# A change to a kernel

A Trainium2 kernel in Tile. Each change is traced through the code before it is run; then its result is given, and at the end why.

## The reference

~~~python
import math
import jax, jax.numpy as jnp
from jax import lax
import numpy as np
D_MODEL = 2048
BATCH = 1
SEQ = 512
DEPTH = 1
SGU_WIDTH = D_MODEL // 2
SGU_CHUNK = 128
SGU_GROUPS = 8
SGU_GROUP_DIM = SGU_WIDTH // SGU_GROUPS
HY_WIDTH = D_MODEL // 2
HY_ORDER = 2
HY_SHORT = 3
HY_EMB = 33
HY_BANDS = (HY_EMB - 1) // 2
HY_FILTER_HIDDEN = 64
HY_DIRS = 2
HY_DECAY_TARGET = 1e-2
HY_FAST_DECAY = 0.3
HY_SLOW_DECAY = 1.5
HY_FILTER_INIT_SCALE = 0.05
N_BRANCHES = 2
D_FF = 4 * D_MODEL
IN_WIDTH = 2 * SGU_WIDTH + (HY_ORDER + 1) * HY_WIDTH + N_BRANCHES * D_MODEL
N_MOD = 6
DEEPNORM_ALPHA = (2.0 * DEPTH) ** 0.25
DEEPNORM_BETA = (8.0 * DEPTH) ** -0.25
LN_EPS = 1e-5
kernel_name = "hybrid_gmlp_hyena_deepnorm_adaln_block"
def layer_norm(x, g, b):
    xf = x.astype(jnp.float32)
    mu = jnp.mean(xf, axis=-1, keepdims=True)
    var = jnp.mean(jnp.square(xf - mu), axis=-1, keepdims=True)
    y = (xf - mu) * lax.rsqrt(var + LN_EPS) * g.astype(jnp.float32) + b.astype(jnp.float32)
    return y.astype(x.dtype)
def spatial_gating(u, v, ln_g, ln_b, w_s, b_s):
    bsz, s, _ = v.shape
    n_chunks = s // SGU_CHUNK
    vn = layer_norm(v, ln_g, ln_b).reshape(bsz, n_chunks, SGU_CHUNK, SGU_GROUPS, SGU_GROUP_DIM)
    mixed = jnp.einsum('gqp,bnpgc->bnqgc', w_s, vn) + b_s.T[None, None, :, :, None]
    return u * mixed.reshape(bsz, s, SGU_WIDTH)
def short_conv(z, w, b):
    s = z.shape[1]
    pad = HY_SHORT // 2
    zp = jnp.pad(z, ((0, 0), (pad, HY_SHORT - 1 - pad), (0, 0)))
    return sum(w[j] * zp[:, j:j + s] for j in range(HY_SHORT)) + b
def hyena_filters(L, w1, b1, w2, b2, freq, w3):
    f32 = jnp.float32
    t = jnp.linspace(0.0, 1.0, L, dtype=f32)[:, None]
    omega = 2.0 * math.pi * jnp.arange(L, dtype=f32)[:, None] / L
    bands = jnp.linspace(1e-4, HY_BANDS - 1, HY_BANDS, dtype=f32)[None, :]
    feats = jnp.concatenate([t, jnp.cos(bands * omega), -jnp.sin(bands * omega)], axis=-1)
    fr = freq.astype(f32)
    h = jnp.sin(fr * (feats @ w1.astype(f32) + b1.astype(f32)))
    h = jnp.sin(fr * (h @ w2.astype(f32) + b2.astype(f32)))
    h = h @ w3.astype(f32)
    min_decay = math.log(HY_DECAY_TARGET) / HY_SLOW_DECAY
    max_decay = math.log(HY_DECAY_TARGET) / HY_FAST_DECAY
    deltas = jnp.abs(jnp.linspace(min_decay, max_decay, HY_WIDTH, dtype=f32))
    window = jnp.exp(-t * deltas)
    return h.reshape(L, HY_DIRS, HY_ORDER, HY_WIDTH) * window[:, None, None, :]
def two_sided_spectrum(h_fwd, h_bwd):
    L, ch = h_fwd.shape
    k = jnp.concatenate([h_fwd.at[0].add(h_bwd[0]), jnp.zeros((1, ch), h_fwd.dtype), h_bwd[:0:-1]], axis=0)
    return jnp.fft.rfft(k, axis=0)
def fft_long_conv(u, k_spec, skip):
    L = u.shape[1]
    uf = u.astype(jnp.float32)
    y = jnp.fft.irfft(jnp.fft.rfft(uf, n=2 * L, axis=1) * k_spec[None], n=2 * L, axis=1)[:, :L]
    return (y + uf * skip.astype(jnp.float32)).astype(u.dtype)
def hyena(z, conv_w, conv_b, w1, b1, w2, b2, freq, w3, skip):
    z = short_conv(z, conv_w, conv_b)
    v, x1, x2 = jnp.split(z, HY_ORDER + 1, axis=-1)
    filt = hyena_filters(z.shape[1], w1, b1, w2, b2, freq, w3)
    y = v
    for n, gate in enumerate((x1, x2)):
        k_spec = two_sided_spectrum(filt[:, 0, n], filt[:, 1, n])
        y = gate * fft_long_conv(y, k_spec, skip[n])
    return y
def setup_inputs(seed: int = 0) -> dict:
    key = jax.random.key(seed)
    keys = iter(jax.random.split(key, 40))
    D = D_MODEL
    L = DEPTH
    def nrm(shape, scale):
        return jax.random.normal(next(keys), shape, jnp.float32) * scale
    return {
        "x": nrm((BATCH, SEQ, D), 1.0),
        "c": nrm((BATCH, D), 1.0),
        "w_ada": nrm((L, D, N_MOD * D), 0.5 * D ** -0.5),
        "b_ada": nrm((L, N_MOD * D), 0.02),
        "w_in": nrm((L, D, IN_WIDTH), D ** -0.5),
        "b_in": nrm((L, IN_WIDTH), 0.02),
        "sgu_ln_g": 1.0 + nrm((L, SGU_WIDTH), 0.05),
        "sgu_ln_b": nrm((L, SGU_WIDTH), 0.02),
        "sgu_w": nrm((L, SGU_GROUPS, SGU_CHUNK, SGU_CHUNK), SGU_CHUNK ** -0.5),
        "sgu_b": 1.0 + nrm((L, SGU_GROUPS, SGU_CHUNK), 0.1),
        "hy_conv_w": nrm((L, HY_SHORT, (HY_ORDER + 1) * HY_WIDTH), HY_SHORT ** -0.5),
        "hy_conv_b": nrm((L, (HY_ORDER + 1) * HY_WIDTH), 0.02),
        "hy_w1": nrm((L, HY_EMB, HY_FILTER_HIDDEN), HY_EMB ** -0.5),
        "hy_b1": nrm((L, HY_FILTER_HIDDEN), 0.1),
        "hy_w2": nrm((L, HY_FILTER_HIDDEN, HY_FILTER_HIDDEN), HY_FILTER_HIDDEN ** -0.5),
        "hy_b2": nrm((L, HY_FILTER_HIDDEN), 0.1),
        "hy_freq": 1.0 + nrm((L, HY_FILTER_HIDDEN), 0.1),
        "hy_w3": nrm((L, HY_FILTER_HIDDEN, HY_DIRS * HY_ORDER * HY_WIDTH), HY_FILTER_INIT_SCALE * HY_FILTER_HIDDEN ** -0.5),
        "hy_skip": nrm((L, HY_ORDER, HY_WIDTH), 0.5),
        "w_branch_a": nrm((L, SGU_WIDTH, D), DEEPNORM_BETA * SGU_WIDTH ** -0.5),
        "w_branch_b": nrm((L, HY_WIDTH, D), DEEPNORM_BETA * HY_WIDTH ** -0.5),
        "w_o": nrm((L, D, D), DEEPNORM_BETA * D ** -0.5),
        "b_o": nrm((L, D), 0.02),
        "ln1_g": 1.0 + nrm((L, D), 0.05),
        "ln1_b": nrm((L, D), 0.02),
        "w_m1": nrm((L, D, D_FF), DEEPNORM_BETA * D ** -0.5),
        "b_m1": nrm((L, D_FF), 0.02),
        "w_m2": nrm((L, D_FF, D), DEEPNORM_BETA * D_FF ** -0.5),
        "b_m2": nrm((L, D), 0.02),
        "ln2_g": 1.0 + nrm((L, D), 0.05),
        "ln2_b": nrm((L, D), 0.02),
    }
def reference(x, c, w_ada, b_ada, w_in, b_in, sgu_ln_g, sgu_ln_b, sgu_w, sgu_b,
              hy_conv_w, hy_conv_b, hy_w1, hy_b1, hy_w2, hy_b2, hy_freq, hy_w3, hy_skip,
              w_branch_a, w_branch_b, w_o, b_o, ln1_g, ln1_b,
              w_m1, b_m1, w_m2, b_m2, ln2_g, ln2_b):
    split_pts = [SGU_WIDTH, 2 * SGU_WIDTH, 2 * SGU_WIDTH + (HY_ORDER + 1) * HY_WIDTH]
    cond = jax.nn.silu(c)
    for l in range(DEPTH):
        mod = (cond @ w_ada[l] + b_ada[l])[:, None, :]
        sh1, sc1, g1, sh2, sc2, g2 = jnp.split(mod, N_MOD, axis=-1)
        h = x * (1.0 + sc1) + sh1
        z = h @ w_in[l] + b_in[l]
        z_u, z_v, z_h, z_g = jnp.split(z, split_pts, axis=-1)
        y_a = spatial_gating(jax.nn.gelu(z_u, approximate=False), jax.nn.gelu(z_v, approximate=False),
                             sgu_ln_g[l], sgu_ln_b[l], sgu_w[l], sgu_b[l]) @ w_branch_a[l]
        y_b = hyena(z_h, hy_conv_w[l], hy_conv_b[l], hy_w1[l], hy_b1[l], hy_w2[l], hy_b2[l],
                    hy_freq[l], hy_w3[l], hy_skip[l]) @ w_branch_b[l]
        gate_a, gate_b = jnp.split(jax.nn.sigmoid(z_g), N_BRANCHES, axis=-1)
        mix = (gate_a * y_a + gate_b * y_b) @ w_o[l] + b_o[l]
        x = layer_norm(DEEPNORM_ALPHA * x + g1 * mix, ln1_g[l], ln1_b[l])
        h = x * (1.0 + sc2) + sh2
        f = jnp.square(jax.nn.relu(h @ w_m1[l] + b_m1[l])) @ w_m2[l] + b_m2[l]
        x = layer_norm(DEEPNORM_ALPHA * x + g2 * f, ln2_g[l], ln2_b[l])
    return x
_drawn_inputs = setup_inputs
def setup_inputs(seed=0):
    import zlib
    import numpy as np
    out = dict(_drawn_inputs(seed))
    spreads = {}
    factors = {'b_ada': 7.731,
     'b_in': 8.0,
     'sgu_ln_g': 64.0,
     'sgu_ln_b': 200.0,
     'sgu_b': 64.0,
     'hy_conv_w': 2.674,
     'hy_conv_b': 8.0,
     'hy_w1': 4.505,
     'hy_b1': 8.0,
     'hy_w2': 3.888,
     'hy_b2': 8.0,
     'hy_freq': 8.0,
     'hy_w3': 3.717,
     'hy_skip': 2.926,
     'b_o': 45.618,
     'ln1_b': 2.839,
     'b_m1': 8.0,
     'b_m2': 8.0,
     'ln2_b': 2.772}
    for name, (base, spread) in spreads.items():
        noise = np.random.default_rng([zlib.crc32(name.encode()), seed]).standard_normal(out[name].shape)
        drawn = base * np.exp(spread * noise) if base else spread * noise
        out[name] = __import__('jax').numpy.asarray(drawn.astype(out[name].dtype))
    for name, factor in factors.items():
        out[name] = (out[name] * factor).astype(out[name].dtype)
    return out
~~~

## The kernel

This version passes the check below. Parts that the changes do not touch are left out, as marked.

~~~python
import math
from contextlib import ExitStack
import numpy as np
import concourse.bass as bass
import concourse.tile as tile
from concourse import mybir
from concourse._compat import with_exitstack
from concourse.masks import make_identity
F32 = mybir.dt.float32
F32R = mybir.dt.float32r
AF = mybir.ActivationFunctionType
OP = mybir.AluOpType
PSUM = bass.MemoryType.PSUM
DRAM = bass.MemoryType.DRAM
P = 128
D = 2048
L = 512
KC = D // P
W = 1024
FF = 8192
SLAB = 8
NSLAB = FF // (SLAB * P)
HID = 64
EMB = 33
# ... lines 25 to 33 left out
def block_kernel(ctx: ExitStack, tc: tile.TileContext, t):
    nc = tc.nc
    const = ctx.enter_context(tc.tile_pool(name="const", bufs=1))
    heap = ctx.enter_context(tc.tile_pool(name="heap", bufs=39))
    actp = ctx.enter_context(tc.tile_pool(name="actp", bufs=KC))
    wts = ctx.enter_context(tc.tile_pool(name="wts", bufs=3))
    small = ctx.enter_context(tc.tile_pool(name="small", bufs=2))
    dram = ctx.enter_context(tc.tile_pool(name="dram", bufs=1, space=DRAM))
    psum = ctx.enter_context(tc.tile_pool(name="psum", bufs=8, space=PSUM))
    ALL = slice(0, L)
    HALVES = slice(0, L // 2), slice(L // 2, L)
    def slot(name, dt=F32):
        return heap.tile([P, 512], dt, name=name, tag="slot")
    def slot_pair(name):
        return slot(name + "h", F32R), slot(name + "l", F32R)
    def act_pair(kc):
        both = actp.tile([P, 1024], F32R, name=f"act{kc}", tag="act")
        return both[:, 0:512], both[:, 512:1024]
    def bank(name):
        return psum.tile([P, 512], F32, name=name, tag="bank")
    def f32(ap):
        return ap.bitcast(F32)
    def load(dst, src):
        nc.sync.dma_start(dst, src)
        return dst
# ... lines 59 to 90 stand in the diff
            if w is None:
                self.done = True
                return
            raw = wts.tile([P, 1024], F32, name="wraw", tag="wraw")
            load(raw, w[cg, kp])
            self.raw.append((raw, (w.name, cg, kp)))
        def take(self, w, cg, kp):
            while self.raw and len(self.ready) <= self.ahead:
                raw, what = self.raw.pop(0)
                hi = wts.tile([P, 1024], F32R, name="whi", tag="whi")
                lo = wts.tile([P, 1024], F32R, name="wlo", tag="wlo")
                split(raw, hi, lo)
                self.ready.append((hi, lo, what))
                self.load()
            hi, lo, what = self.ready.pop(0)
            assert what == (w.name, cg, kp), (what, w.name, cg, kp)
            return hi, lo
    weights = Weights()
    background = []
    def dense_steps(out, w, cg, pairs, act, tok=ALL, by_token=False, stages=None, tail=False):
        n = tok.stop - tok.start
        full = [bank(f"d{i}") for i in range(4)]
        out.extend(b[:, :n] for b in full)
        def products(i, kp, hi, lo):
            for j in range(2):
                kc = 2 * kp + j
                ah, al = act[kc]
                first, last = kc == 0, kc == 2 * pairs - 1
# ... lines 119 to 129 left out
        kept = []
        for kp in range(pairs):
# ... lines 132 to 151 left out
    def dense(*args, **kw):
        out = []
        for _ in dense_steps(out, *args, **kw):
            pass
        return out
# ... lines 157 to 166 left out
    def cload(name, shape):
        return load(const.tile(list(shape), F32, name="c_" + name), t[name])
    hw1 = cload("hw1", (EMB, HID))
    featT = load(slot("featT")[:EMB], t["featT"])
    hcol = cload("hcol", (HID, 3))
    hw2 = cload("hw2", (HID, HID))
    bada = cload("bada", (P, 6, KC))
    cond = const.tile([P, D], F32, name="cond")
    for h in range(4):
        c_ = slice(512 * h, 512 * (h + 1))
# ... lines 177 to 181 left out
    mean4 = const.tile([P, P], F32, name="mean4")
    nc.vector.memset(mean4, 1.0 / 512.0)
    dots = const.tile([P, 6, KC, 2], F32, name="dots")
    mod = const.tile([P, 6, KC], F32, name="mod")
    class Modulation:
        def __init__(self, order, room=lambda: 0):
            self.order, self.raw, self.room = [(m, kc, h) for m, kc in order for h in range(2)], [], room
        def load(self):
            early = sum(r[0] for r in self.raw)
            more = early < min(self.room(), 8)
            if self.order and (more or len(self.raw) - early < 3):
                m, kc, h = self.order.pop(0)
                if more:
                    raw = actp.tile([P, 1024], F32, name="araw", tag="act")
                else:
                    raw = wts.tile([P, 1024], F32, name="araw", tag="araw")
                load(raw, t["ada"][m, kc, h])
                self.raw.append((more, raw, m, kc, h))
        def step(self):
            _, raw, m, kc, h = self.raw.pop(0)
            nc.vector.scalar_tensor_tensor(raw, raw, 1.0, cond[:, 1024 * h:1024 * (h + 1)], op0=OP.mult,
                                           op1=OP.mult, accum_out=dots[:, m, kc, h:h + 1])
            if len(self.raw) < 8:
                self.load()
# ... lines 206 to 212 stand in the diff
        def __init__(self, w, x, hid, out):
            self.out = out[:HID]
            ps = bank("flt")
            nc.tensor.matmul(ps[:HID], w, x, start=True, stop=True)
            nc.scalar.activation(self.out, ps[:HID], AF.Identity, bias=hfb[:, hid:hid + 1], scale=hcol[:, 2:3])
        def finish(self):
            s, k, x = self.out, slot("sine_k")[:HID], slot("sine_x")[:HID]
            nc.vector.tensor_scalar(k, s, 1.0 / TWO_PI, MAGIC, op0=OP.mult, op1=OP.add)
            for c in (C1, C2, C3):
                nc.vector.tensor_scalar(x, k, -MAGIC, -c, op0=OP.add, op1=OP.mult)
                nc.vector.tensor_tensor(s, s, x, op=OP.add)
            nc.vector.tensor_scalar(s, s, math.pi, -math.pi, op0=OP.min, op1=OP.max)
            nc.scalar.activation(s, s, AF.Sin)
            return s
    def table(name, tiles):
        out = [load(slot(name), t[name][i]) for i in range(tiles)]
        def columns(k):
            return out[k // 4][:, k % 4 * P:(k % 4 + 1) * P]
        return columns
    class Forward:
        def __init__(self, src, cs):
            self.src, self.cs = src, cs
        def minus(self, out, a, b):
            if self.cs:
                nc.vector.scalar_tensor_tensor(out, a, -1.0, b, op0=OP.mult, op1=OP.add)
            else:
                nc.vector.tensor_tensor(out, a, b, op=OP.subtract)
        def even(self):
            ee = bank("f_ee")
            nc.tensor.matmul(ee, fc(4 * self.cs), self.src[0], start=True, stop=True)
            self.e0, self.ea = slot("bf_e0"), slot("bf_ea")
            nc.scalar.copy(self.e0, ee)
            self.eo = bank("f_eo")
            nc.tensor.matmul(self.eo, fc(4 * self.cs + 1), self.src[2], start=True, stop=True)
        def odd(self):
            self.o = []
            for cols in ((2, 3), (6, 8)) if self.cs == 0 else ((6, 7), (2, 9)):
                o = bank("f_o")
                for i, k in enumerate(cols):
                    nc.tensor.matmul(o, fc(k), self.src[2 * i + 1], start=(i == 0), stop=(i == 1))
                self.o.append(o)
        def sums(self, tiles):
            nc.vector.tensor_tensor(self.ea, self.e0, self.eo, op=OP.add)
            self.minus(self.e0, self.e0, self.eo)
            for half, e in enumerate((self.ea, self.e0)):
                o = self.o[half]
                nc.vector.tensor_tensor(tiles[half], e, o, op=OP.add)
                self.minus(tiles[2 + half], e, o)
# ... lines 261 to 273 stand in the diff
        def fetch(self, n):
            o, hf, cs = PARTS[n]
            if cs == 0:
                self.w = [slot("w3") for _ in range(2)]
                for d in range(2):
# ... lines 279 to 288 stand in the diff
                nc.gpsimd.tensor_tensor(wf, wf, wb, op=OP.subtract)
            k, w = (HID, self.w[0]) if cs else (HID + 1, self.sum)
            self.src = []
            for cl in range(4):
                ps = bank("flt")
# ... lines 294 to 315 stand in the diff
        hi, lo = act_pair(kc)
        sc, sh = mod[:, 1, kc:kc + 1], mod[:, 0, kc:kc + 1]
        nc.scalar.activation(hi, xt, AF.Identity, bias=sh, scale=sc)
# ... lines 319 to 383 stand in the diff
            n = 8 * which + 4 * hf + i
            z, y = slot("hz"), slot("hy")
            nc.scalar.activation(z, ps[i], AF.Identity, bias=bin_c[:, 16 + n:17 + n], scale=1.0)
            nc.scalar.activation(y, ps[i], AF.Identity, bias=cb[:, n:n + 1], scale=hcw[:, n, 1:2])
            nc.vector.scalar_tensor_tensor(y[:, 1:], z[:, :L - 1], hcw[:, n, 0:1], y[:, 1:],
                                           op0=OP.mult, op1=OP.add)
            nc.vector.scalar_tensor_tensor(y[:, :L - 1], z[:, 1:], hcw[:, n, 2:3], y[:, :L - 1],
# ... lines 391 to 396 stand in the diff
            nc.tensor.transpose(ps[:, i * P:(i + 1) * P], src[i].rearrange("c (p k) -> c k p", k=4)[:, cl, :], ident)
        x = slot("tok")
        nc.scalar.copy(x, ps)
        dst.append(x)
    class Conv:
        def __init__(self, o, hf):
            self.o, self.hf, self.u, self.c, self.s, self.k = o, hf, [], [], [], []
        def odd(self):
            self.fw = [Forward(self.u, cs) for cs in range(2)]
            got = []
            for cs in range(2):
                one, three, x, y = bank("f_1"), bank("f_3"), slot("odd"), slot("odd")
                nc.tensor.matmul(three, fc(4 * cs + 3), self.u[3], start=True, stop=True)
                nc.scalar.copy(x, three)
                nc.tensor.matmul(one, fc(4 * cs + 2), self.u[1], start=True, stop=True)
                nc.vector.tensor_tensor(y, one, x, op=OP.add)
                nc.vector.tensor_tensor(x, one, x, op=OP.subtract)
                got.append((y, x))
            (ca, sb), (sa, cb) = got
            self.fw[0].o, self.fw[1].o = (ca, cb), (sa, sb)
        def even(self, cs):
            fw, out = self.fw[cs], (self.c, self.s)[cs]
            fw.even()
# ... lines 420 to 427 stand in the diff
            ck, sk = self.k[i]
            c_, s_, x = self.c[i], self.s[i], slot("prod")
            nc.vector.tensor_tensor(x, s_, sk, op=OP.mult)
            nc.vector.tensor_tensor(sk, c_, sk, op=OP.mult)
            nc.vector.tensor_tensor(c_, c_, ck, op=OP.mult)
            nc.vector.tensor_tensor(s_, s_, ck, op=OP.mult)
            nc.vector.tensor_tensor(c_, c_, x, op=OP.subtract)
            nc.vector.tensor_tensor(s_, s_, sk, op=OP.add)
        def fold(self, part):
            def both(a, b):
                s = slot("sum")
                nc.vector.tensor_tensor(s, a, b, op=OP.add)
                nc.vector.tensor_tensor(a, a, b, op=OP.subtract)
                return s, a
            if part < 2:
                x = (self.c, self.s)[part]
                a, am = both(x[0], x[2])
                b, bm = both(x[1], x[3])
            if part == 0:
                self.ce, self.co = both(a, b)
                self.ca, self.cb = am, bm
            elif part == 1:
                self.so, self.se = both(am, bm)
                self.sa, self.sb = a, b
            else:
                x1, x3 = both(self.ca, self.sb)
                y1, y3 = both(self.sa, self.cb)
                self.y = (self.ce, self.se), (x1, y1), (self.co, self.so), (x3, y3)
    COLUMN = 0, 2, 1, 3
    def inverse(y, cl, gate, dst):
        ps = bank("inv")
        for cs in range(2):
            nc.tensor.matmul(ps, ic(4 * cs + COLUMN[cl]), y[cl][cs], start=(cs == 0), stop=(cs == 1))
# ... lines 461 to 472 stand in the diff
        bh, bl = slot_pair("B")
        split(gate, bh, bl)
        Bp.append((bh, bl))
    def do(f, *args):
        return lambda: f(*args)
    c1, c2 = [Conv(0, hf) for hf in range(2)], [Conv(1, hf) for hf in range(2)]
    xg = [], []
    def into(conv, src):
        return {1: [do(to_tokens, src, cl, conv.u) for cl in range(2)],
                2: [do(to_tokens, src, cl, conv.u) for cl in range(2, 4)],
                3: [do(conv.odd)], 4: [do(conv.even, 0), do(conv.fetch, 0)], 5: [do(conv.even, 1), do(conv.fetch, 1)],
                6: [do(conv.times, 0), do(conv.fetch, 2)], 7: [do(conv.times, 1), do(conv.fetch, 3)]}
    def between(conv):
        return {0: [do(conv.times, 2)], 1: [do(conv.times, 3)], 2: [do(conv.fold, 0)], 3: [do(conv.fold, 1)],
                4: [do(conv.fold, 2)]}
    def out_of(conv, gate, dst, after):
        return {1: [do(to_tokens, gate, cl, dst) for cl in range(2)],
                2: [do(to_tokens, gate, cl, dst) for cl in range(2, 4)],
                3: [lambda: [inverse(conv.y, cl, dst[cl], got) for cl in (0, 2)]],
                4: [lambda: [inverse(conv.y, cl, dst[cl], got) for cl in (1, 3)], lambda: after.u.extend(dst)],
                6: [do(after.odd)], 7: [do(after.even, 0)]}
    def merged(*parts):
        out = {}
        for p_ in parts:
            for k, v in p_.items():
# ... lines 498 to 523 stand in the diff
        for i in range(4):
            n = 40 + 16 * branch + 4 * cg + i
            s_ = slot("sg")
# ... lines 527 to 535 stand in the diff
            mix.append(sg[i])
    zv = [[None, None] for _ in range(4)]
    mv = const.tile([P, 4, 2], F32, name="mv")
    st = const.tile([P, 4, 2, 6], F32, name="st")
    for hf in range(2):
        bb = load(slot("bvb"), t["b_v"][hf:hf + 1].broadcast_to([P, 512]))
        ps = dense(t["w_in"], 2 + hf, 8, h1, by_token=True)
        for i in range(4):
            zv[i][hf] = slot(f"zv{i}{hf}")
            nc.vector.tensor_tensor(zv[i][hf], ps[i], bb, op=OP.add)
        for i in range(4):
            nc.scalar.activation(zv[i][hf], zv[i][hf], AF.Gelu)
        for i in range(4):
            nc.vector.bn_stats(st[:, i, hf], zv[i][hf])
    def normed():
        for i in range(4):
            nc.vector.bn_aggr(mv[:, i], st[:, i])
        return rstd_of(mv[:, :, 1])
    def norm_rows(hf):
        return [load(slot("sln"), t[n][hf:hf + 1].broadcast_to([P, 512])) for n in ("sgu_g", "sgu_lb")]
    def norm(hf, i):
        (lg, lb), z = ln_rows[hf], zv[i][hf]
        nc.vector.tensor_scalar(z, z, mv[:, i, 0:1], rv[:, i:i + 1], op0=OP.subtract, op1=OP.mult)
# ... lines 559 to 565 left out
        ps = bank("mix")
# ... lines 567 to 573 left out
    mixed = [], []
# ... lines 575 to 577 left out
    stages = {1 + i: [do(norm, 0, i)] for i in range(4)}
    stages.update({5: [do(norm, 1, 0)], 6: [do(norm, 1, 1), do(rows, 0)], 7: [do(norm, 1, 2), do(norm, 1, 3)]})
    sg = gate(0, 0, stages)
    for hf in range(2):
        stages = {k: [do(spatial, k // 3, i, mixed[k // 3]) for i in (2 * (k % 3) - 2, 2 * (k % 3) - 1)]
# ... lines 583 to 585 left out
        ps = dense(t["w_in"], hf, 8, h1, stages=stages)
# ... lines 587 to 598 left out
    for cg in range(4):
        if cg:
            sg = gate(0, cg)
        ps = dense(t["w_a"], cg, 4, Ap,
                   stages={k: [do(parts, 3 * k + j) for j in range(3)] for k in range(4)} if cg == 3 else None)
# ... lines 604 to 610 left out
    for kc in range(12, KC):
        parts(kc)
    class Norm:
# ... lines 614 to 616 left out
        def first(self, chunks):
# ... lines 618 to 626 left out
        def add(self, chunks, fresh=False, tok=ALL):
# ... lines 628 to 638 left out
        def sums(self, tok):
            ps = bank("ln_ps")
            for k, acc in enumerate((self.s, self.s2)):
                for i in range(2):
                    c0 = tok.start + i * P
                    nc.tensor.matmul(ps[:, 2 * k + i:2 * k + i + 1], acc[:, c0:c0 + P], inv_d, start=True, stop=True)
            m = small.tile([P, 4], F32, name="ln_m", tag="ln_m")
            nc.vector.tensor_copy(m, ps[:, 0:4])
            v = small.tile([P, 2], F32, name="ln_v", tag="ln_v")
            nc.vector.tensor_mul(v, m[:, 0:2], m[:, 0:2])
            nc.vector.tensor_tensor(v, m[:, 2:4], v, op=OP.subtract)
            nc.vector.tensor_scalar(v, v, 0.0, None, op0=OP.max)
            r = rstd_of(v)
            nc.vector.scalar_tensor_tensor(m[:, 0:2], m[:, 0:2], -1.0, r, op0=OP.mult, op1=OP.mult)
            self.cols = r, m
# ... lines 654 to 672 left out
    gbo, a2, s2, ag, ab = (lnc[:, i] for i in range(5))
# ... lines 674 to 687 left out
    def add_to(ln, ps, gate_, cg, count, tok=ALL):
# ... lines 689 to 717 left out
    for cg in range(4):
        stages = {2: [do(residual, 4 * cg + i) for i in range(4)]}
# ... lines 720 to 735 left out
    def hidden(ps, n0, f, tok=ALL):
# ... lines 737 to 757 left out
    w1, w2 = t["w_m1"], t["w_m2"]
    n1 = SLAB // 4
    for s in range(NSLAB):
        f = []
        for cg in range(n1):
# ... lines 763 to 768 left out
            else:
                stages = {k: [do(skip_path, 2 * k + j) for j in range(2)] for k in range(8)} if n0 == 4 else None
# ... lines 771 to 776 left out
        for cg in range(3):
            stages = {}
            if cg == 1:
                stages = {2: [do(first_group, ln2)], 3: [(lambda n=n: ln2.shifted(r1[n])) for n in range(4, 8)]}
            if cg == 2:
                stages = {k: [(lambda n=n: ln2.shifted(r1[n])) for n in range(8 + 2 * k, 10 + 2 * k)] for k in range(4)}
            add_to(ln2, dense(w2, 4 * s + cg, SLAB // 2, f, stages=stages), g2, cg, cg > 0)
        add_to(ln2, dense(w2, 4 * s + 3, SLAB // 2, f, HALVES[0], tail=True), g2, 3, True, HALVES[0])
        ps = dense(w2, 4 * s + 3, SLAB // 2, f, HALVES[1], tail=True,
                   stages={1: [do(ln2.sums, HALVES[0])], "tail": [do(ln2.spread, HALVES[0])] + [
# ... lines 787 to 798 left out
def _transforms():
# ... lines 800 to 803 left out
    fwd = np.zeros((3, 128, 512), np.float32)
# ... lines 805 to 810 left out
def _features():
# ... lines 812 to 816 left out
    feats = np.concatenate([tt, np.cos(arg), -np.sin(arg)], axis=-1).astype(f)
    lo, hi = math.log(1e-2) / 1.5, math.log(1e-2) / 0.3
    deltas = np.abs(np.linspace(lo, hi, W)).astype(f)[None, :]
    win = np.exp((-tt * deltas).astype(f)).astype(f)
    return np.ascontiguousarray(feats.T), win
def _blocks(w, pairs_last=True):
    k, n = w.shape
    a = w.reshape(k // 256, 2, 128, n // 512, 512).transpose(3, 0, 2, 1, 4)
    return np.ascontiguousarray(a).reshape(n // 512, k // 256, 128, 1024)
def _layout(x, c, w_ada, b_ada, w_in, b_in, sgu_ln_g, sgu_ln_b, sgu_w, sgu_b,
            hy_conv_w, hy_conv_b, hy_w1, hy_b1, hy_w2, hy_b2, hy_freq, hy_w3, hy_skip,
            w_branch_a, w_branch_b, w_o, b_o, ln1_g, ln1_b,
            w_m1, b_m1, w_m2, b_m2, ln2_g, ln2_b):
    con = np.ascontiguousarray
    col = lambda v: con(v.reshape(-1, 128).T)
    feats, win = _features()
    fwd, inv = _transforms()
# ... lines 834 to 840 stand in the diff
    a["skip"] = con(hy_skip[0].reshape(2, 2, 512))
    a["xT"] = con(x[0].T).reshape(KC, 128, L)
    a["ada"] = con(w_ada[0].T.reshape(6, KC, 128, 2, 1024).transpose(0, 1, 3, 2, 4))
    a["bada"] = con(b_ada[0].reshape(6, KC, 128).transpose(2, 0, 1))
    a["w_in"] = _blocks(w_in[0])
    a["bin"] = col(b_in[0])
    a["b_v"] = con(b_in[0][W:2 * W]).reshape(2, 512)
    cw = np.concatenate([hy_conv_w[0], hy_conv_b[0][None]], axis=0)
    a["hcw"] = con(cw.reshape(4, 24, 128).transpose(2, 1, 0))
    a["sgu_g"], a["sgu_lb"] = con(sgu_ln_g[0]).reshape(2, 512), con(sgu_ln_b[0]).reshape(2, 512)
    a["sgu_w"] = con(sgu_w[0].reshape(2, 4, 128, 128).transpose(0, 3, 1, 2)).reshape(2, 128, 512)
    a["sgu_b"] = con(sgu_b[0]).reshape(2, 512)
    a["w_a"], a["w_b"], a["w_o"] = _blocks(w_branch_a[0]), _blocks(w_branch_b[0]), _blocks(w_o[0])
    vecs = np.stack([b_o[0], ln1_g[0], ln1_b[0], b_m2[0], ln2_g[0], ln2_b[0]])
    a["cols"] = con(vecs.reshape(6, KC, 128).transpose(2, 0, 1))
    a["w_m1"], a["bm1"] = _blocks(w_m1[0]), col(b_m1[0])
    m2 = w_m2[0].reshape(NSLAB, SLAB // 2, 2, 128, 4, 512).transpose(0, 4, 1, 3, 2, 5)
    a["w_m2"] = con(m2).reshape(NSLAB * 4, SLAB // 2, 128, 1024)
# ... lines 859 to 874 left out
~~~

## The check

Each version is built for the chip and then run in the instruction-level simulator with its race detector on. The run must end, and the outputs must be finite and agree with the reference within bounds. A version can fail by a data race, a semaphore race, a deadlock, NaN or inf, wrong values, a read of memory that it has not written, or a refusal by the build. The simulator fills memory that was never written with NaN and refuses most reads of bytes that still belong to an earlier tile. Tile gives a tile its slot at its first write; tiles of one tag take their slots in the order in which the code first writes them, while other ready work may be reordered; a deadlock over slots is found when the kernel is built.

## Change 1, to the kernel above

~~~diff
--- before.py
+++ after.py
@@ -59,32 +59,40 @@
     def split(src, hi, lo):
         nc.scalar.copy(hi, src)
         nc.vector.tensor_tensor(lo, src, f32(hi), op=OP.subtract)
-    def groups():
-        w_in = t["w_in"]
-        for cg in range(4, 10):
-            yield w_in, cg, 8
-        for cg in range(4):
-            yield w_in, 14 + cg, 8
-            yield t["w_b"], cg, 4
-        for cg in (2, 3, 10, 0, 1):
-            yield w_in, cg, 8
-        for cg in range(4):
-            yield t["w_a"], cg, 4
-            if cg < 3:
-                yield w_in, 11 + cg, 8
-        for cg in (0, 1, 2, 3, 3):
-            yield t["w_o"], cg, 8
-        for s in range(NSLAB):
-            n = SLAB // 4
-            if s == 0:
-                yield t["w_m1"], 0, 8
-            for cg in range(n):
-                yield t["w_m1"], s * n + cg, 8
-            for cg in (0, 1, 2, 3) if s < NSLAB - 1 else (0, 1, 2, 3, 3):
-                yield t["w_m2"], s * 4 + cg, SLAB // 2
+    def blocks():
+        w_in, w_o, w1, w2 = t["w_in"], t["w_o"], t["w_m1"], t["w_m2"]
+        for kp in range(8):
+            for cg in (4, 5):
+                yield w_in, cg, kp
+        def groups():
+            for cg in (6, 7, 8, 9, 14):
+                yield w_in, cg
+            for cg in range(4):
+                if cg < 3:
+                    yield w_in, 15 + cg
+                yield t["w_b"], cg
+            for cg in (2, 3, 10, 0, 1):
+                yield w_in, cg
+            for cg in range(4):
+                yield t["w_a"], cg
+                if cg < 3:
+                    yield w_in, 11 + cg
+            for cg in (0, 1, 2, 3, 3):
+                yield w_o, cg
+            for s in range(NSLAB):
+                n = SLAB // 4
+                if s == 0:
+                    yield w1, 0
+                for cg in range(n):
+                    yield w1, s * n + cg
+                for cg in (0, 1, 2, 3) if s < NSLAB - 1 else (0, 1, 2, 3, 3):
+                    yield w2, s * 4 + cg
+        for w, cg in groups():
+            for kp in range(w.shape[1]):
+                yield w, cg, kp
     class Weights:
         def __init__(self):
-            self.blocks = ((w, cg, kp) for w, cg, n in groups() for kp in range(n))
+            self.blocks = blocks()
             self.raw, self.ready, self.ahead, self.done = [], [], 1, False
         def load(self):
             w, cg, kp = next(self.blocks, (None, 0, 0))
@@ -206,7 +214,7 @@
     def mod_sum(m, kc):
         nc.vector.tensor_tensor(mod[:, m, kc], dots[:, m, kc, 0], dots[:, m, kc, 1], op=OP.add)
         nc.vector.tensor_tensor(mod[:, m, kc], mod[:, m, kc], bada[:, m, kc], op=OP.add)
-    spec = dram.tile([2, 4, 2, P, 512], F32, name="spec")
+    spec = dram.tile([2, 2, 4, 2, P, 512], F32, name="spec")
     hfb = const.tile([HID, 2], F32, name="hfb")
     nc.vector.tensor_scalar(hfb, hcol[:, 0:2], hcol[:, 2:3], None, op0=OP.mult)
     class Sine:
@@ -261,13 +269,13 @@
     PARTS = [(o, hf, cs) for o, hf in ((1, 1), (1, 0), (0, 0), (0, 1)) for cs in range(2)]
     class Filters:
         def __init__(self):
-            self.one = Sine(hw1, featT, 0, slot("sine")).finish()
+            self.one = Sine(hw1, featT, 0, slot("sine"))
             self.a2 = slot("sine")
             nc.gpsimd.memset(self.a2[HID:], 0.0)
             nc.gpsimd.memset(self.a2[HID:HID + 1, 0:1], 1.0)
-            self.stores, self.kept = [], {}
+            self.stores, self.kept, self.win = [], {}, []
         def middle(self):
-            self.two = Sine(hw2, self.one, 1, self.a2)
+            self.two = Sine(hw2, self.one.finish(), 1, self.a2)
         def ready(self):
             self.two.finish()
             self.a2 = self.a2.rearrange("h (p k) -> h k p", k=4)
@@ -279,10 +287,11 @@
                     load(self.w[d][:HID], t["w3"][o, hf, d])
                 self.sum = slot("w3p")
                 load(self.sum[HID:HID + 1], t["skip"][o, hf:hf + 1])
-            if n in (0, 2, 6):
-                self.win = [load(slot("win"), t["win"][hf, cl]) for cl in range(4)]
+            if n == 0:
+                for i in (2, 3, 0, 1):
+                    self.win.append(load(actp.tile([P, 1024], F32, name="win", tag="act"), t["win"][i]))
         def taps(self, n):
-            cs = n % 2
+            hf, cs = PARTS[n][1:]
             if cs == 0:
                 wf, wb = (w[:HID] for w in self.w)
                 nc.gpsimd.tensor_tensor(self.sum[:HID], wf, wb, op=OP.add)
@@ -294,22 +303,24 @@
                 nc.tensor.matmul(ps, self.a2[:k, cl, :], w[:k], start=True, stop=True)
                 x = slot("flt")
                 nc.scalar.copy(x, ps)
-                nc.gpsimd.tensor_tensor(x, x, self.win[cl], op=OP.mult)
+                win = self.win[2 * (1 - hf) + cl // 2][:, cl % 2 * 512:(cl % 2 + 1) * 512]
+                nc.gpsimd.tensor_tensor(x, x, win, op=OP.mult)
                 self.src.append(x)
+        def store(self):
             for dst, x in self.stores:
                 nc.sync.dma_start(dst, x)
             self.stores = []
-        def transform(self, n, tiles=()):
+        def transform(self, n):
             o, hf, cs = PARTS[n]
-            sp = list(tiles) or [slot("spec") for _ in range(4)]
-            if o:
-                self.stores = [(spec[hf, i, cs], sp[i]) for i in range(4)]
+            sp = [slot("spec") for _ in range(4)]
+            if o or hf:
+                self.stores.extend((spec[o, hf, i, cs], sp[i]) for i in range(4))
             else:
                 self.kept[hf, cs] = sp
             fw = Forward(self.src, cs)
             fw.even()
             fw.odd()
-            return lambda: fw.sums(sp)
+            fw.sums(sp)
     h1 = []
     def first_input(kc, xt):
         mod_sum(slice(0, 2), kc)
@@ -319,65 +330,6 @@
         nc.scalar.activation(xt, xt, AF.Identity, bias=sh, scale=sc)
         nc.gpsimd.tensor_tensor(lo, xt, f32(hi), op=OP.subtract)
         h1.append((hi, lo))
-    flt = Filters()
-    for h in range(4):
-        c_ = cond[:, 512 * h:512 * (h + 1)]
-        s_ = slot("silu")
-        nc.scalar.activation(s_, c_, AF.Sigmoid)
-        nc.vector.tensor_tensor(c_, c_, s_, op=OP.mult)
-    for m in (1, 4):
-        nc.vector.tensor_scalar(bada[:, m], bada[:, m], 1.0, None, op0=OP.add)
-    ada = Modulation(((m, kc) for kc in range(KC) for m in range(2)), lambda: KC - 2 - len(h1))
-    for _ in range(4):
-        ada.load()
-    def x_chunk(kc):
-        return load(slot("xT"), t["xT"][kc]) if kc < KC else None
-    xt = [x_chunk(0)]
-    flt.middle()
-    for _ in range(4):
-        ada.step()
-    xt.append(x_chunk(1))
-    for _ in range(4):
-        ada.load()
-    flt.fetch(0)
-    first_input(0, xt[0])
-    flt.ready()
-    weights.load()
-    ps_v = []
-    group = dense_steps(ps_v, t["w_in"], 4, 8, h1)
-    fw = None
-    for m in range(KC // 2):
-        kc = 2 * m + 1
-        xt.append(x_chunk(kc + 1))
-        for _ in range(4):
-            ada.step()
-        first_input(kc, xt[kc])
-        xt.append(x_chunk(kc + 2))
-        if m == 0:
-            weights.load()
-            weights.load()
-        next(group)
-        if fw is not None:
-            fw()
-        flt.taps(m)
-        if m < KC // 2 - 1:
-            flt.fetch(m + 1)
-        if m == 0:
-            fc = table("fwd", 3)
-        if m < KC // 2 - 1:
-            for _ in range(4):
-                ada.step()
-            first_input(kc + 1, xt[kc + 1])
-            fw = flt.transform(m)
-        if m == 1:
-            bin_c = cload("bin", (P, 72))
-            hcw = cload("hcw", (P, 24, 4))
-            cb = const.tile([P, 24], F32, name="cb")
-        if m == 4:
-            nc.vector.tensor_tensor(cb, hcw[:, :, 1], bin_c[:, 16:40], op=OP.mult)
-            nc.vector.tensor_tensor(cb, cb, hcw[:, :, 3], op=OP.add)
-    weights.ahead = 2
-    next(group, None)
     def short_conv(ps, which, hf):
         out = []
         for i in range(4):
@@ -391,6 +343,66 @@
                                            op0=OP.mult, op1=OP.add)
             out.append(y)
         return out
+    flt = Filters()
+    silu = [slot("silu") for _ in range(4)]
+    quarters = [cond[:, 512 * h:512 * (h + 1)] for h in range(4)]
+    for s_, c_ in zip(silu, quarters):
+        nc.scalar.activation(s_, c_, AF.Sigmoid)
+    ada = Modulation(((m, kc) for kc in range(KC) for m in range(2)), lambda: KC - 2 - len(h1) - len(flt.win))
+    for _ in range(3):
+        ada.load()
+    flt.fetch(0)
+    flt.middle()
+    for s_, c_ in zip(silu, quarters):
+        nc.vector.tensor_tensor(c_, c_, s_, op=OP.mult)
+    for m in (1, 4):
+        nc.vector.tensor_scalar(bada[:, m], bada[:, m], 1.0, None, op0=OP.add)
+    flt.ready()
+    xt = []
+    def x_load():
+        if len(xt) < KC:
+            xt.append(load(slot("xT"), t["xT"][len(xt)]))
+    def x_chunk():
+        x_load()
+        for _ in range(4):
+            ada.step()
+        first_input(len(h1), xt[len(h1)])
+    x_load()
+    fc = table("fwd", 3)
+    for _ in range(5):
+        ada.load()
+    flt.taps(0)
+    for n in range(8):
+        if n < 7:
+            flt.fetch(n + 1)
+        x_chunk()
+        if n < 7:
+            flt.taps(n + 1)
+        if n < 6:
+            flt.store()
+        flt.transform(n)
+        if n >= 5:
+            weights.load()
+    flt.win = []
+    ps_v = [], []
+    two = [dense_steps(ps, t["w_in"], 4 + i, 8, h1) for i, ps in enumerate(ps_v)]
+    yv = []
+    for kp in range(8):
+        x_chunk()
+        for i, group in enumerate(two):
+            next(group)
+            if kp == 7:
+                next(group, None)
+                yv.append(short_conv(ps_v[i], 0, i))
+        if kp == 1:
+            bin_c = cload("bin", (P, 72))
+            hcw = cload("hcw", (P, 24, 4))
+            cb = const.tile([P, 24], F32, name="cb")
+        if kp == 4:
+            nc.vector.tensor_tensor(cb, hcw[:, :, 1], bin_c[:, 16:40], op=OP.mult)
+            nc.vector.tensor_tensor(cb, cb, hcw[:, :, 3], op=OP.add)
+    flt.store()
+    weights.ahead = 2
     def to_tokens(src, cl, dst):
         ps = bank("tr")
         for i in range(4):
@@ -420,8 +432,8 @@
             out.extend([slot("fw"), slot("fw"), *fw.o])
             fw.sums(out)
         def fetch(self, i):
-            if self.o:
-                self.k.append([load(slot("spec"), spec[self.hf, i, cs]) for cs in range(2)])
+            if self.o or self.hf:
+                self.k.append([load(slot("spec"), spec[self.o, self.hf, i, cs]) for cs in range(2)])
             else:
                 self.k.append([flt.kept[self.hf, cs][i] for cs in range(2)])
         def times(self, i):
@@ -461,12 +473,12 @@
         nc.vector.tensor_tensor(gate, ps, gate, op=OP.mult)
         dst.append(gate)
     Bp = []
-    def inverse_T(y, i, gate):
+    def inverse_T(conv, i, gate):
         s = slice(i * P, (i + 1) * P)
         ps = bank("inv2")
         for cl in range(4):
             for cs in range(2):
-                nc.tensor.matmul(ps[:, cl * P:(cl + 1) * P], y[cl][cs][:, s], ic(4 * cs + COLUMN[cl]),
+                nc.tensor.matmul(ps[:, cl * P:(cl + 1) * P], conv.y[cl][cs][:, s], ic(4 * cs + COLUMN[cl]),
                                  start=(cs == 0), stop=(cs == 1))
         g = gate.rearrange("c (p k) -> c p k", k=4)
         nc.vector.tensor_tensor(g, ps.rearrange("c (k p) -> c p k", k=4), g, op=OP.mult)
@@ -498,26 +510,19 @@
                 out.setdefault(k, []).extend(v)
         return out
     got = []
-    yv0 = short_conv(ps_v, 0, 0)
-    def last_filter():
-        pairs = [wts.tile([P, 1024], F32, name="spec", tag="araw") for _ in range(2)]
-        flt.transform(7, [x[:, 512 * i:512 * (i + 1)] for x in pairs for i in range(2)])()
-    yv1 = short_conv(dense(t["w_in"], 5, 8, h1, stages=merged({0: [last_filter]}, into(c1[0], yv0))), 0, 1)
-    yx0 = short_conv(dense(t["w_in"], 6, 8, h1, stages=merged(between(c1[0]), into(c1[1], yv1))), 1, 0)
+    yx0 = short_conv(dense(t["w_in"], 6, 8, h1, stages=into(c1[0], yv[0])), 1, 0)
+    yx1 = short_conv(dense(t["w_in"], 7, 8, h1, stages=merged(between(c1[0]), into(c1[1], yv[1]))), 1, 1)
     ic = table("inv", 2)
-    yx1 = short_conv(dense(t["w_in"], 7, 8, h1, stages=merged(
-        between(c1[1]), out_of(c1[0], yx0, xg[0], c2[0]))), 1, 1)
     def last(conv):
         return {1: [do(conv.even, 1), do(conv.fetch, 0)], 2: [do(conv.times, 0), do(conv.fetch, 1)],
                 3: [do(conv.times, 1), do(conv.fetch, 2)], 4: [do(conv.times, 2), do(conv.fetch, 3)],
                 5: [do(conv.times, 3)], 6: [do(conv.fold, 0)], 7: [do(conv.fold, 1), do(conv.fold, 2)]}
-    x20 = short_conv(dense(t["w_in"], 8, 8, h1, stages=merged(last(c2[0]), out_of(c1[1], yx1, xg[1], c2[1]))), 2, 0)
-    x21 = short_conv(dense(t["w_in"], 9, 8, h1, stages=merged(
-        last(c2[1]), {2 + i: [(lambda i=i: inverse_T(c2[0].y, i, x20[i]))] for i in range(4)})), 2, 1)
+    def back(conv, gates, first):
+        return {first + i: [do(inverse_T, conv, i, gates[i])] for i in range(4)}
+    x20 = short_conv(dense(t["w_in"], 8, 8, h1, stages=merged(
+        between(c1[1]), out_of(c1[0], yx0, xg[0], c2[0]))), 2, 0)
+    x21 = short_conv(dense(t["w_in"], 9, 8, h1, stages=merged(last(c2[0]), out_of(c1[1], yx1, xg[1], c2[1]))), 2, 1)
     ada = Modulation((m, kc) for m in (2, 4, 3, 5) for kc in range(KC))
-    for _ in range(3):
-        ada.load()
-    background.extend([ada.step] * 128)
     def gate(branch, cg, stages=None):
         ps = dense(t["w_in"], 10 + 4 * branch + cg, 8, h1, stages=stages)
         out = []
@@ -527,9 +532,15 @@
             nc.scalar.activation(s_, ps[i], AF.Sigmoid, bias=bin_c[:, n:n + 1], scale=1.0)
             out.append(s_)
         return out
+    gates = [gate(1, 0, merged(last(c2[1]), back(c2[0], x20, 2)))]
+    for _ in range(3):
+        ada.load()
+    background.extend([ada.step] * 96 + [lambda: (ada.step(), ada.step())] * 16)
     mix = []
     for cg in range(4):
-        sg = gate(1, cg, {2 + i: [(lambda i=i: inverse_T(c2[1].y, i, x21[i]))] for i in range(4)} if cg == 0 else None)
+        if cg < 3:
+            gates.append(gate(1, cg + 1, back(c2[1], x21, 1) if cg == 0 else None))
+        sg = gates.pop(0)
         ps = dense(t["w_b"], cg, 4, Bp)
         for i in range(4):
             nc.vector.tensor_tensor(sg[i], sg[i], ps[i], op=OP.mult)
@@ -834,7 +845,7 @@
     a = {}
     a["c"] = con(c)
     a["featT"], a["fwd"], a["inv"] = feats, fwd, inv
-    a["win"] = con(win.reshape(128, 4, 2, 512).transpose(2, 1, 0, 3))
+    a["win"] = con(win.reshape(128, 2, 2, 2, 512).transpose(3, 1, 0, 2, 4)).reshape(4, 128, 1024)
     a["hw1"], a["hw2"] = con(hy_w1[0]), con(hy_w2[0])
     a["hcol"] = con(np.stack([hy_b1[0], hy_b2[0], hy_freq[0]], axis=1))
     a["w3"] = con(hy_w3[0].reshape(HID, 2, 2, 2, 512).transpose(2, 3, 1, 0, 4))
~~~

### Trace

1. Hunks in order.
   - `groups()` becomes `blocks()`: the order of weight blocks (tag `wraw`, then `whi`/`wlo`).
   - `spec`: DRAM tile gains a leading `o` axis.
   - `Filters.__init__`/`middle`: the first `finish()` moves later; `win` starts as an empty list.
   - `fetch`: windows load once, into four `act` tiles.
   - `taps`: a new window index; the flush of stores becomes `store()`.
   - `transform`: stores for `o or hf`; `sums` is called at once.
   - The old prologue is removed and a new one added: silu, ada, an eight-trip filter loop, then two interleaved dense groups.
   - `Conv.fetch`, `inverse_T`, the stage dictionaries, `back` and `gates` are altered.
   - Host layout of `win` is altered.

2. Weight order. `take` asserts `what == (w.name, cg, kp)`. The new loop advances cg 4 then cg 5 for each kp, and `blocks()` yields `for kp in range(8): for cg in (4, 5)`, the same order. Next come dense 6, 7, 8, 9, then `gate(1, 0)` = 14, then for cg 0..2 `gate(1, cg + 1)` = 15 + cg followed by `w_b` cg, then `w_b` 3. The generator yields `(6, 7, 8, 9, 14)` and then `15 + cg`, `w_b cg`. `w.shape[1]` is 8 for w_in, 4 for w_b (1024/256), 8 for w_o and w_m1, and 4 for w_m2 (`SLAB // 2`). The assertion holds.

3. Weight slots. Three `weights.load()` at n = 5, 6, 7 fill three `wraw` buffers. The first `take` with `ahead` 1 splits two blocks, loading one after each, and pops one. With `ahead` 1, at most two pairs are ready plus one in use, against three buffers. Closed by `len(self.ready) <= self.ahead`.

4. PSUM. Two open groups take 4 + 4 banks of `bufs=8`. Is a ninth bank requested while both are open? In the kp loop `x_chunk` calls `ada.step` and `first_input`, which use no bank; `short_conv` only reads banks. All transforms precede this loop. The interior of `dense_steps` is partly left out, but its printed allocation is four banks. No demand for a ninth is visible.

5. `spec` indices. `PARTS` runs (1,1), (1,0), (0,0), (0,1), each with cs 0 and 1. Stored: o = 1, both halves, and (0,1). Kept: (0,0). `Conv.fetch` loads for `self.o or self.hf` and otherwise uses `flt.kept[self.hf, cs][i]`. Writers and readers agree in index. Flushes: trips n < 6 flush transforms 0..3; transforms 6 and 7 are flushed by the `flt.store()` after the kp loop, traced before c1[1] fetches. Ordering through a DRAM tile is by tracked accesses.

6. Window layout. `win.reshape(128, 2, 2, 2, 512)` has axes p, k//2, k%2, hf, column. After `transpose(3, 1, 0, 2, 4)` block index is 2·hf + k//2, with k%2 selecting a 512-column half. Loads go in order 2, 3, 0, 1, so hf = 1 sits at list places 0, 1, matching `2 * (1 - hf) + cl // 2`. The half is `cl % 2 * 512`. Correct.

7. `act` pool, 16 slots. Three early araw, four win, five more araw: 12. `room` is 14 − len(h1) − len(win), so at h1 = 4 the early araw limit is 6 and 4 + 4 + 6 = 14. `flt.win = []` follows the last `taps(7)`, raising the room from 2 to 6 at h1 = 8. The count stays inside 16, and the windows' last reads precede the pairs that follow.

8. Filter loop by hand. Before it: `flt.taps(0)`. Within a trip: `flt.fetch(n + 1)`, `x_chunk()`, `flt.taps(n + 1)`, `flt.store()`, `flt.transform(n)`. Do `taps` and `transform` share state? `taps` has `self.src = []` and then `self.src.append(x)`; `transform` has `fw = Forward(self.src, cs)`, with no index by n.
   - n = 0: `taps(0)` left src = taps of part 0 (o 1, hf 1, cs 0). `taps(1)` rebinds `self.src` to part 1. `transform(0)` then reads part 1's taps.
   - n = 3: `taps(4)` binds part 4 (o 0, hf 0, cs 0); `transform(3)` handles part 3 (o 1, hf 0, cs 1) from them.
   - n = 6: `taps(7)` runs first; `transform(6)` reads part 7.
   - n = 7: no `taps`; `transform(7)` reads part 7, the only right one.

9. Could the old src be held elsewhere? `Forward.__init__` captures the list passed when constructed, and construction is inside `transform(n)`, after the rebinding. All lines of `taps` from `def taps` to `self.src.append(x)` are printed, the middle ones with no save of the former list. The former code called `taps(m)` and then `transform(m)` with no `taps` between, so its single attribute was enough. The suspicion stands.

10. What the values become. Part 0 should be the cosine spectrum of the forward plus backward filter, with the skip row (`HID + 1, self.sum`). It instead transforms `self.w[0]`, which is `wf - wb` with only HID rows, so skip is absent. Part 1 should be the sine transform of the difference for (1,1) and receives part 2's sum taps for (1,0), another channel half. Seven of eight spectra are transforms of the wrong tensor. They are finite: the tiles are written, windows are loaded, and `Sin` is clamped to ±π.

11. Does anything fail earlier? `self.w` for `taps(n + 1)` is bound by `fetch(n + 1)` or the preceding even fetch, so it is present. The src tiles of part 0 have a writer and the gpsimd multiply but no matmul reader; that is no read fault. Heap near the loop's end: 8 kept, 8 spec, 3 fwd, 4 src, 2 butterfly, one or two x, plus filter weights and `a2`: about 30 of 39.

12. Heap later. In dense 7: c1[0] values 8, yx0 4, c1[1] values 8, kernels about 4 to 8, fwd 3, with yx1 near the end and inv 2 afterwards: in the thirties. In dense 8 at stage 2: y of c1[0] and the c and s tiles of c1[1] 16, yx0 and its tokens 8, yx1 4, tables 5, totalling 33 plus short transients. Tight, yet no cycle emerges.

13. Other reorderings. `bin_c`, `hcw` and `cb` are made at kp = 1 and 4, before `short_conv` at kp = 7. `inverse_T(conv, ...)` reads `conv.y` when called: c2[0] folds finish at stage 7 of dense 9, before gate(1,0); c2[1] folds finish at stage 7 of gate(1,0), before `back(c2[1], x21, 1)`. Background steps: 96 + 16·2 = 128, the former count. These close.

14. Weighing. The certain fault is step 8: the Hyena filters of parts 0..6 come from the next part's taps on every schedule. Both hyena orders feed `w_b`, the mix and then the output, and the skip term is lost in the cosine spectra, so the error is large. A slot deadlock is only a remote possibility. The forecast is a run that ends with finite but wrong outputs.

Verdict before the run: it gives wrong values (chance of passing: 3 in 100).

### Result

The version gave wrong values.

~~~text
output 0 (1, 512, 2048): relative error 9.131e-01 (under 2e-2 is asked for); farthest at (0, 468, 1706): -10.129254341125488 for 0.3908592164516449
~~~

## Trying a fix

Step 8 found it: the relative error 9.131e-01, with -10.129254341125488 for 0.3908592164516449 at (0, 468, 1706), fits `transform(n)` receiving the taps of part n + 1 for parts 0 to 6. A queue of taps keeps the one-part lead that reordering the calls would lose.

~~~diff
--- before.py
+++ after.py
@@ -274,5 +274,5 @@
             nc.gpsimd.memset(self.a2[HID:], 0.0)
             nc.gpsimd.memset(self.a2[HID:HID + 1, 0:1], 1.0)
-            self.stores, self.kept, self.win = [], {}, []
+            self.stores, self.kept, self.win, self.src = [], {}, [], []
         def middle(self):
             self.two = Sine(hw2, self.one.finish(), 1, self.a2)
@@ -298,5 +298,4 @@
                 nc.gpsimd.tensor_tensor(wf, wf, wb, op=OP.subtract)
             k, w = (HID, self.w[0]) if cs else (HID + 1, self.sum)
-            self.src = []
             for cl in range(4):
                 ps = bank("flt")
@@ -318,5 +317,5 @@
             else:
                 self.kept[hf, cs] = sp
-            fw = Forward(self.src, cs)
+            fw = Forward([self.src.pop(0) for _ in range(4)], cs)
             fw.even()
             fw.odd()
~~~

`taps` appends four tiles per part and `transform` removes the oldest four, so each part meets its own taps and the list ends empty. Eight tap tiles now live at once: near trip 6, with 8 kept, 4 spectra, 3 tables, filter weights and temporaries, about 31 of 39 heap slots. A deadlock over slots looks unlikely. A second wrong value hidden by the large error is the remaining risk; the window, weight and spectrum orders read as consistent. Chance of passing: 88 in 100.

The patched version passed the check.

The pass confirms that pairing each part with its own taps brings the outputs within bounds and exposes no second fault; the patched version was not run on a chip. The patch cures the fault and adds no ordering wait of its own. The lead of `taps` is kept, at the price of four more heap tiles held; about 31 of 39 stays an estimate, though the build found no slot deadlock.

## Why change 1 failed

The rule comes from the code: an attribute holds only its last binding, so a list passed from `taps` to `transform` survives only until the next `taps`. The earlier loop protected the single `self.src` by running `flt.transform` before another `flt.taps`. A chip would be harmed too (not run): the program itself names the wrong tiles.

The trace in hindsight. Steps 8 and 9 decided it: the first followed the trips by hand, the second ruled out another holder of the old list.

Recounted: seven of eight spectra wrong; 12 `act` tiles after the eight early loads (8 araw and 4 windows); room 2 then 6 at h1 = 8; 96 + 16·2 = 128 background steps; 16 + 8 + 4 + 5 = 33 heap tiles.

The heap estimates in steps 11 and 12 are partial counts, and step 4 rests on left-out lines of `dense_steps`. The failing run already showed that no slot deadlock stops the build, and the patched version passes with four more tap tiles held. It changes neither the weight order, the `spec` indices nor the window layout, so steps 2, 5 and 6 stand as well. The trace named no second fault, and the pass shows none.

To carry over. When a software-pipelined loop moves a producer for part n + 1 ahead of the consumer of part n, check each Python attribute that passes data between them: if it holds one binding, the consumer reads the next part, and the generated program has no hazard to report.
